# A change to a kernel

A Trainium2 kernel in Tile. Each change is traced through the code before it is run; then its result is given, and at the end why.

## The inputs

From the reference program:

~~~python
D_MODEL = 1024
BATCH = 1
SEQ = 512
DEPTH = 1
PLE_DIM = 256
D_FF = 4 * D_MODEL
EPS = 1e-6
RET_HEADS = 4
RET_DK = 128
RET_DV = 256
RET_CHUNK = 128
RET_QK = RET_HEADS * RET_DK
RET_V = RET_HEADS * RET_DV
ATT_PATTERNS = ((128, 1), (512, 4), (2048, 16))
N_GROUPS = len(ATT_PATTERNS)
ATT_HEADS = 4
ATT_HD = 128
ATT_W = ATT_HEADS * ATT_HD
ROPE_THETA = 10000.0
N_BRANCH = 2
IN_SIZES = (RET_QK, RET_QK, RET_V, RET_V,
            N_GROUPS * ATT_W, N_GROUPS * ATT_W, N_GROUPS * ATT_W,
            N_BRANCH * D_MODEL)
D_IN = int(sum(IN_SIZES))
IN_OFFSETS = tuple(int(o) for o in np.cumsum(IN_SIZES)[:-1])
kernel_name = "hybrid_gated_retention_dilated_attn_block"
_drawn_inputs = setup_inputs
def setup_inputs(seed: int = 0) -> dict:
    key = jax.random.key(seed)
    ks = jax.random.split(key, 20)
    f32 = jnp.float32
    def nrm(k, shape, scale):
        return jax.random.normal(k, shape, f32) * scale
    def gain(k, shape):
        return 1.0 + 0.02 * jax.random.normal(k, shape, f32)
    return {
        "x": nrm(ks[0], (BATCH, SEQ, D_MODEL), 1.0),
        "p": nrm(ks[1], (DEPTH, BATCH, SEQ, PLE_DIM), 1.0),
        "w_in": nrm(ks[2], (DEPTH, D_MODEL, D_IN), D_MODEL ** -0.5),
        "b_gate": nrm(ks[3], (DEPTH, N_BRANCH * D_MODEL), 0.01),
        "g_mix": gain(ks[4], (DEPTH, D_MODEL)),
        "q_gain": gain(ks[5], (DEPTH, N_GROUPS, ATT_HD)),
        "k_gain": gain(ks[6], (DEPTH, N_GROUPS, ATT_HD)),
        "ret_gn": gain(ks[7], (DEPTH, RET_V)),
        "w_ret_out": nrm(ks[8], (DEPTH, RET_V, D_MODEL), RET_V ** -0.5),
        "w_att_out": nrm(ks[9], (DEPTH, ATT_W, D_MODEL), ATT_W ** -0.5),
        "w_o": nrm(ks[10], (DEPTH, D_MODEL, D_MODEL), D_MODEL ** -0.5),
        "g_mlp": gain(ks[11], (DEPTH, D_MODEL)),
        "w_up": nrm(ks[12], (DEPTH, D_MODEL, D_FF), D_MODEL ** -0.5),
        "w_down": nrm(ks[13], (DEPTH, D_FF, D_MODEL), D_FF ** -0.5),
        "g_ple": gain(ks[14], (DEPTH, D_MODEL)),
        "w_ple_proj": nrm(ks[15], (DEPTH, PLE_DIM, D_MODEL), PLE_DIM ** -0.5),
        "w_ple_gate": nrm(ks[16], (DEPTH, D_MODEL, D_MODEL), D_MODEL ** -0.5),
    }
def setup_inputs(seed=0):
    import zlib
    import numpy as np
    out = dict(_drawn_inputs(seed))
    spreads = {}
    factors = {'b_gate': 28.29,
     'g_mix': 4.202,
     'q_gain': 39.781,
     'k_gain': 39.525,
     'ret_gn': 21.755,
     'g_mlp': 12.223,
     'g_ple': 200.0,
     'p': 8.0,
     'w_ple_proj': 8.0,
     'w_ple_gate': 8.0}
    for name, (base, spread) in spreads.items():
        noise = np.random.default_rng([zlib.crc32(name.encode()), seed]).standard_normal(out[name].shape)
        drawn = base * np.exp(spread * noise) if base else spread * noise
        out[name] = __import__('jax').numpy.asarray(drawn.astype(out[name].dtype))
    for name, factor in factors.items():
        out[name] = (out[name] * factor).astype(out[name].dtype)
    return out
~~~

## The kernel

This version passes the check below. Parts that the changes do not touch are left out, as marked.

~~~python
from contextlib import ExitStack
import numpy as np
import concourse.bacc as bacc
import concourse.bass as bass
import concourse.tile as tile
from concourse import mybir
from concourse.bass_utils import run_bass_kernel_spmd
from concourse.masks import make_identity
F32 = mybir.dt.float32
F32R = mybir.dt.float32r
AF = mybir.ActivationFunctionType
ALU = mybir.AluOpType
AX = mybir.AxisListType
P = 128
S = 512
D = 1024
NT = S // P
KD = D // P
DFF = 4 * D
NF = DFF // 512
H = 4
HD = 128
NG = 3
DIL = 4
EPS = 1e-6
SCALE = HD ** -0.5
NEG = -3.0e38
WARM = 10
GG = (2, 4)
RQ, RK, RV, RG = 0, 512, 1024, 2048
AQ, AK, AV = 3072, 4608, 6144
GR, GA = 7680, 8704
def shape_constants():
    f = np.float32
    pos = np.arange(S, dtype=f)
    lin = np.arange(64, dtype=f) * f(1 / 63)
    ret = (1 / (10000.0 ** lin.astype(np.float64)).astype(f)).astype(f)
    rope = np.power(10000.0, (-np.arange(0, HD, 2, dtype=f) / f(HD)).astype(np.float64)).astype(f)
    cst = np.zeros((2, S, 2, HD), f)
    for n, fr in enumerate((rope, ret)):
        ang = (pos[:, None] * fr[None]).astype(np.float64)
        c, s = np.cos(ang).astype(f), np.sin(ang).astype(f)
        cst[n, :, 0] = np.concatenate([c, c], 1)
        cst[n, :, 1] = np.concatenate([-s, s], 1)
    i, j = np.arange(P)[:, None], np.arange(P)[None]
    mask = np.full((P, 4 * P), NEG, f)
    mask[:, 0:P][j >= i] = 0.0
    mask[:, P : 2 * P][j <= i] = 0.0
    mask[:, 2 * P : 3 * P][j <= i] = 0.0
    mask[:, 3 * P :][(j <= i) & ((i - j) % 4 == 0)] = 0.0
    log_g = np.log1p(-np.exp2(-5.0 - np.arange(H, dtype=np.float64)))
    dec = np.zeros((P, 2 * H + 1, P), f)
    for h in range(H):
        dec[:, h] = np.where(i <= j, np.exp(log_g[h] * np.maximum(j - i, 0)) * HD ** -0.5, 0.0)
        dec[:, H + h] = np.exp(log_g[h] * (j + 1))
        dec[:, 2 * H, h] = np.exp(log_g[h] * (P - 1 - i[:, 0])) * HD ** -0.5
    return {"c_rot": cst.reshape(2 * S, 2 * HD), "c_mask": mask, "c_dec": dec.reshape(P, -1)}
CHUNK_DECAY = [float(np.exp(P * np.log1p(-np.exp2(-5.0 - h)))) for h in range(H)]
def R(ap):
    return ap.bitcast(F32R)
class Block:
    def __init__(self, ctx, tc, a):
        self.tc, self.nc, self.a = tc, tc.nc, a
        pool = lambda n, b, **k: ctx.enter_context(tc.tile_pool(name=n, bufs=b, **k))
        self.const = pool("const", 1)
        self.wraw = pool("wraw", 6)
# ... lines 67 to 69 left out
        self.tabp = pool("tabp", 4)
        self.sm = pool("sm", 8)
        self.psg = pool("psg", 4, space=bass.MemoryType.PSUM)
        self.psa = pool("psa", 4, space=bass.MemoryType.PSUM)
        self.dram = pool("dram", 1, space=bass.MemoryType.DRAM)
# ... lines 75 to 78 left out
        self.done = set()
        self.pinned = False
        self.hook = None
        self.plan, self.raws, self.loaded, self.used = [], [], [], 0
    def later(self, lag, fn, key=None):
        self.queue.append((self.clock + lag, fn, key))
    def pop(self, i):
        _, fn, key = self.queue.pop(i)
        fn()
        if key is not None:
            self.done.add(key)
    def tick(self):
        self.clock += 1
        for i, (ready, _, _) in enumerate(self.queue):
            if ready <= self.clock:
                self.pop(i)
                return
    def force(self, key):
        while key not in self.done:
            self.pop(0)
    def nm(self, s):
        self.n += 1
        return f"{s}{self.n}"
    def big(self, s="b"):
        return self.bigp.tile([P, 4, 512], F32, tag="big", name=self.nm(s))
    def tmp(self, s="t"):
        return self.tmpp.tile([P, 512], F32, tag="tmp", name=self.nm(s))
    def small(self, w, s="s"):
        return self.sm.tile([P, w], F32, tag=f"sm{w}", name=self.nm(s))
    def bank(self, s="pa"):
        return self.psa.tile([P, 512], F32, tag="psa", name=self.nm(s))
    def gbank(self, s="pg"):
        return self.psg.tile([P, 512], F32, tag="psg", name=self.nm(s))
    def evac(self, out, in_, scale=None):
# ... lines 113 to 119 left out
    AHEAD = 2
    def plan_rows(self, w, c0, nk, r0=0):
        for u in range(nk // 2):
            self.plan.append((w[r0 + 256 * u : r0 + 256 * (u + 1), c0 : c0 + 512], None))
    def plan_seven(self, w, r0):
# ... lines 125 to 136 left out
        for u in range(2):
            self.plan.append(((q(0, 0, u), q(0, 1, u)), None))
    def plan_cols(self, w, c0, nk):
        for u in range(nk // 4):
            self.plan.append((w[512 * u : 512 * (u + 1), c0 : c0 + 256], None))
    def fetch(self, n):
        while len(self.raws) < min(len(self.plan), n):
            src, g0 = self.plan[len(self.raws)]
            add = None
            if isinstance(src, tuple):
                src, add = src[0], src[1:]
            if src is None:
                self.raws.append((self.raws[add[0]][0], add[1]))
                continue
            raw = self.wraw.tile([P, 1024], F32, tag="raw", name=self.nm("raw"))
            k = src.shape[0] // P
            raw = raw.rearrange("p (k n) -> p k n", k=k)
            rows = lambda v: v.rearrange("(k p) n -> p k n", p=P)
            self.nc.sync.dma_start(raw, rows(src))
            if add is not None:
                g0 = self.wraw.tile([P, 1024], F32, tag="raw", name=self.nm("raw2")).rearrange("p (k n) -> p k n", k=k)
                self.nc.sync.dma_start(g0, rows(add[0]))
            self.raws.append((raw, g0))
    def ahead(self, n):
        while len(self.loaded) < min(len(self.plan), self.used + n):
            i = len(self.loaded)
            self.fetch(i + 1)
            raw, g0 = self.raws[i]
            src = self.plan[i][0]
            if isinstance(src, tuple) and src[0] is None:
                self.nc.vector.tensor_tensor(raw, raw, self.raws[g0][0], op=ALU.subtract)
                g0 = None
            elif isinstance(src, tuple):
                self.nc.vector.tensor_tensor(raw, raw, g0, op=ALU.add)
                g0 = None
            self.loaded.append(self.split_unit(raw, g0))
    def units(self, n):
        self.ahead(n + (0 if self.pinned else self.AHEAD))
        out = self.loaded[self.used : self.used + n]
        self.used += n
        return out
    def split_unit(self, raw, g0):
        nc = self.nc
        k = raw.shape[1]
        hi = self.wsp.tile([P, 1024], F32, tag="whi", name=self.nm("whi")).rearrange("p (k n) -> p k n", k=k)
        lo = self.wsp.tile([P, 1024], F32, tag="wlo", name=self.nm("wlo")).rearrange("p (k n) -> p k n", k=k)
        if g0 is None:
            for i in range(k) if self.pinned else [slice(0, k)]:
                if self.hook is not None:
                    self.hook(i)
                self.pin(nc.scalar.activation(R(hi[:, i]), raw[:, i], AF.Copy))
                nc.vector.tensor_tensor(R(lo[:, i]), raw[:, i], hi[:, i], op=ALU.subtract)
        else:
            for i in range(k):
                g = self.gcol[:, g0 + i : g0 + i + 1]
                self.pin(nc.scalar.activation(R(hi[:, i]), raw[:, i], AF.Copy, scale=g))
                nc.vector.scalar_tensor_tensor(R(lo[:, i]), raw[:, i], g, hi[:, i], op0=ALU.mult, op1=ALU.subtract)
        return R(hi), R(lo)
    def cols_gemm_halves(self, act, nk, consume, need):
        banks = [self.gbank() for _ in range(4)]
        nu = nk // 4
        us = self.units(2 * nu)
        for half in range(2):
# ... lines 200 to 202 left out
            for n in range(4):
# ... lines 204 to 211 left out
                if half == 1:
                    consume(n, banks[n])
    def mm3(self, ps, sh, sl, mh, ml, first, last, more=False):
        t = self.nc.tensor
        t.matmul(ps, sh, mh, start=first, stop=False, skip_group_check=more)
        t.matmul(ps, sh, ml, start=False, stop=False, skip_group_check=more)
        t.matmul(ps, sl, mh, start=False, stop=last, skip_group_check=more)
    def rows_gemm(self, act, nk, consume, perm=False, group=2, need=None, halves=False):
        banks = [None] * NT
        nu = nk // 2
        for u0 in range(0, nu, group):
            us = self.units(min(group, nu - u0))
            for t in range(NT):
                if need is not None:
                    need(t)
                if u0 == 0:
                    banks[t] = self.gbank()
                cols = [slice(0, 512)] if not (halves and t == NT - 1) else [slice(0, 256), slice(256, 512)]
                for c in cols:
                    if c.start:
                        banks[t] = self.gbank()
                    for u, (wh, wl) in enumerate(us):
                        for k in range(2):
                            kk = 2 * (u0 + u) + k
                            sh, sl = self.stat(act, kk, t, perm)
                            self.mm3(banks[t][:, c], sh, sl, wh[:, k, c], wl[:, k, c], kk == 0, kk == nk - 1)
                        if u0 + u < nu - 1:
                            self.tick()
                    if u0 + len(us) == nu:
                        if len(cols) > 1:
                            consume(t, banks[t], c)
                        else:
                            consume(t, banks[t])
                        self.tick()
# ... lines 246 to 251 left out
    def cols_gemm(self, act, nk, consume):
        banks = [self.gbank(), self.gbank()]
        nu = nk // 4
        us = self.units(nu)
        for n in range(2):
            for u, (wh, wl) in enumerate(us):
                for k in range(4):
# ... lines 259 to 265 left out
                    if k % 2:
                        self.tick()
    def pin(self, ins):
        if self.pinned:
            self.tc.keep_in_program_order(ins)
    def rstd(self, ss, w, count):
        v, r = self.small(w, "v"), self.small(w, "r")
        self.nc.vector.tensor_scalar(v, ss, 1.0 / count, EPS, op0=ALU.mult, op1=ALU.add)
        self.nc.gpsimd.tensor_tensor(r, v, self.mhalf[:, :w], op=ALU.pow)
        return r
    def split_T(self, src, t, gcol, c, dst):
        nc = self.nc
        for part in src:
            n = part.shape[1] // P
            ps = self.bank("pt")
            for k in range(n):
                nc.tensor.transpose(ps[:, k * P : (k + 1) * P], part[:, k * P : (k + 1) * P], self.ident)
            for k in range(n):
                if gcol is None:
                    break
                i, o = ps[:, k * P : (k + 1) * P], slice(t * P, (t + 1) * P)
                kk = c + k
                g = gcol(kk)
                hi, lo = dst[0][kk // 4][:, kk % 4, o], dst[1][kk // 4][:, kk % 4, o]
                nc.scalar.activation(R(hi), i, AF.Copy, scale=g)
                nc.vector.scalar_tensor_tensor(R(lo), i, g, hi, op0=ALU.mult, op1=ALU.subtract)
            if gcol is None:
                pv = ps.rearrange("p (k t) -> p k t", k=4)
                hi, lo = (d[c // 4][:, :, t * P : (t + 1) * P] for d in dst)
                self.pin(nc.scalar.activation(R(hi), pv, AF.Copy))
                nc.vector.tensor_tensor(R(lo), pv, hi, op=ALU.subtract)
            c += n
    def norm_T(self, x, t, goff, dst, key, lag):
        nc = self.nc
        ss = self.small(2, "ss")
        for h in range(2):
            j = self.tmp("j")
            self.pin(nc.scalar.activation(j, x[:, h * 512 : (h + 1) * 512], AF.Square, accum_out=ss[:, h : h + 1]))
        s1 = self.small(1, "s1")
        nc.vector.tensor_tensor(s1, ss[:, 0:1], ss[:, 1:2], op=ALU.add)
        r = self.rstd(s1, 1, D)
        for h in range(2):
            y = self.tmp("y")
            nc.vector.tensor_scalar(y, x[:, h * 512 : (h + 1) * 512], r, None, op0=ALU.mult)
            gain = None if goff is None else lambda k: self.gcol[:, goff + k : goff + k + 1]
            self.later(lag, lambda y=y, h=h: self.split_T([y], t, gain, 4 * h, dst), (key, t, h))
    def new_act(self, nbig, s):
        return ([self.big(s + "h") for _ in range(nbig)], [self.big(s + "l") for _ in range(nbig)])
    def setup(self):
        nc, a = self.nc, self.a
        self.gcol = self.const.tile([P, 48], F32, name="gcol")
        nc.sync.dma_start(self.gcol, a["vec_cols"])
        xr = [self.big("xr") for _ in range(2)]
        self.x_cols = [xr[k // 4][:, k % 4] for k in range(KD)]
        for u in range(KD // 2):
            src, _ = self.plan[u]
            raw = self.wraw.tile([P, 1024], F32, tag="raw", name=self.nm("raw")).rearrange("p (k n) -> p k n", k=2)
            for k in range(2):
                c = slice((2 * u + k) * P, (2 * u + k + 1) * P)
                nc.sync.dma_start(self.x_cols[2 * u + k], a["x_cols"][c])
                nc.sync.dma_start(raw[:, k], src[k * P : (k + 1) * P])
            self.raws.append((raw, None))
        self.x_tiles = []
        xb = [self.big("x") for _ in range(2)]
        for t in range(NT):
            v = xb[t // 2].rearrange("p (t c) n -> p t (c n)", t=2)[:, t % 2]
            nc.sync.dma_start(v, a["x"][0, t * P : (t + 1) * P])
            self.x_tiles.append(v)
        self.ident = self.const.tile([P, P], F32, name="ident")
        make_identity(nc, self.ident)
        warm = self.tmp("warm")
        nc.vector.memset(warm, 0.0)
        wb, wps = warm.bitcast(mybir.dt.bfloat16), self.bank("warm")
        for _ in range(WARM):
            nc.tensor.matmul(wps, wb[:, :P], wb[:, :512], start=True, stop=True)
        self.mhalf = self.const.tile([P, H], F32, name="mhalf")
        nc.gpsimd.memset(self.mhalf, -0.5)
    def load_tables(self):
# ... lines 344 to 349 left out
        mg = self.big("mg")
        self.mask = mg[:, 0]
        nc.sync.dma_start(self.mask, a["c_mask"])
        gv = mg.rearrange("p a b -> p (a b)")[:, 512:].rearrange("p (n w) -> p n w", n=4)
        for n, name in enumerate(("q_gain", "k_gain")):
            g = a[name][0]
            nc.sync.dma_start(gv[:, 2 * n], bass.AP(tensor=g.tensor, offset=g.offset, ap=[[0, P], [1, NG * HD]]))
            for half in range(2):
                nc.sync.dma_start(
                    gv[:, 2 * n + 1].rearrange("p (g e) -> p g e", g=NG)[:, :, half * 64 : half * 64 + 64],
                    bass.AP(tensor=g.tensor, offset=g.offset + 64 * (1 - half), ap=[[0, P], [HD, NG], [1, 64]]))
        self.gains = gv
    def first_panel(self, consume):
        nc = self.nc
# ... lines 364 to 370 left out
        self.pinned = True
# ... lines 372 to 375 left out
        self.pinned = False
        banks = [self.gbank() for _ in range(NT)]
        def part(t, k):
            wh, wl = us[k // 2]
            sh, sl = self.stat(self.hT, k, t, False)
            self.mm3(banks[t], sh, sl, wh[:, k % 2], wl[:, k % 2], k == 0, k == KD - 1)
        for k in range(KD // 2):
            for t in range(NT):
                part(t, k)
        self.token_factors()
        for t in range(NT):
            for k in range(KD // 2, KD):
                part(t, k)
            consume(t, banks[t])
            self.ahead(1 + t // 2)
            self.tick()
    def embed(self):
        nc = self.nc
        pT = self.big("pT")
        raw = self.big("praw")[:, 0:2]
        nc.sync.dma_start(raw, self.a["p_cols"].rearrange("(k p) t -> p k t", p=P))
        hi, lo = pT[:, 0:2], pT[:, 2:4]
        nc.scalar.activation(R(hi), raw, AF.Copy)
        nc.vector.tensor_tensor(R(lo), raw, hi, op=ALU.subtract)
        self.pp_dram = self.dram.tile([S, D], F32, name="pp_dram", tag="pp_dram")
        for half in range(2):
            def store(t, ps):
                o = self.tmp("pp")
                self.evac(o, ps)
                nc.sync.dma_start(self.pp_dram[t * P : (t + 1) * P, 512 * half : 512 * (half + 1)], o)
            self.rows_gemm(([hi], [lo]), 2, store)
    def token_factors(self):
        nc = self.nc
        ss = self.small(NT, "ss")
        for t in range(NT):
            j = self.big("j").rearrange("p a b -> p (a b)")[:, :D] if t == 0 else j
            nc.scalar.activation(j, self.x_tiles[t], AF.Square, accum_out=ss[:, t : t + 1])
        v = self.small(NT, "v")
        self.r = self.const.tile([P, NT], F32, name="r")
        nc.vector.tensor_scalar(v, ss, 1.0 / D, EPS, op0=ALU.mult, op1=ALU.add)
        nc.gpsimd.tensor_tensor(self.r, v, self.mhalf[:, :NT], op=ALU.pow)
        d = self.dram.tile([S, 1], F32, name="r_dram", tag="r_dram")
        nc.sync.dma_start(d.rearrange("(t p) c -> p (t c)", p=P), self.r)
        self.r_perm = self.const.tile([P, NT], F32, name="r_perm")
        nc.sync.dma_start(self.r_perm, d.rearrange("(l r) c -> l (r c)", r=DIL))
    def spread_factors(self):
        ps = self.bank("pc")
        for t in range(NT):
            self.nc.tensor.transpose(ps[:, t * P : (t + 1) * P], self.r[:, t : t + 1].to_broadcast([P, P]), self.ident)
        self.r_free = self.tabp.tile([P, S], F32, tag="tab", name="r_free")
        self.nc.scalar.activation(self.r_free, ps, AF.Copy)
    def rotate(self, zn, C, Sn):
        nc = self.nc
        t1, t2, o = self.tmp("ro"), self.tmp("ro"), self.tmp("ro")
        v4 = lambda ap: ap.rearrange("p (h e) -> p h e", h=H)
        bc = lambda ap, w: ap.unsqueeze(1).to_broadcast([P, H, w])
        nc.vector.tensor_tensor(v4(t1), v4(zn), bc(C, HD), op=ALU.mult)
        for half in range(2):
            o0, i0 = half * 64, 64 - half * 64
            nc.vector.tensor_tensor(v4(t2)[:, :, o0 : o0 + 64], v4(zn)[:, :, i0 : i0 + 64],
                                    bc(Sn[:, o0 : o0 + 64], 64), op=ALU.mult)
        nc.vector.tensor_tensor(o, t1, t2, op=ALU.add)
        return o
    def heads_T(self, rots, perm, lag):
        out = self.big("hT")
        def head(h):
# ... lines 442 to 451 left out
    def tables(self, g, n):
        C = self.tabp.tile([P, NT, HD], F32, tag="tab", name=self.nm("C"))
        Sn = self.tabp.tile([P, NT, HD], F32, tag="tab", name=self.nm("S"))
# ... lines 455 to 459 left out
    def att_proj(self, g, n):
        nc = self.nc
        lazy = g == 0 and n == 0
        tabs = [] if lazy else [self.tables(g, n)]
        rots = []
        def consume(t, ps):
            ss = self.small(H, "ss")
            j = self.tmp("j")
            zn = self.tmp("zn")
            nc.scalar.activation(zn, ps, AF.Copy, scale=self.r[:, t : t + 1])
            ps = zn
            for h in range(H):
                c = slice(h * HD, (h + 1) * HD)
                nc.scalar.activation(j[:, c], ps[:, c], AF.Square, accum_out=ss[:, h : h + 1])
            r = self.rstd(ss, H, HD)
            nc.vector.tensor_tensor(zn.rearrange("p (h e) -> p h e", h=H), zn.rearrange("p (h e) -> p h e", h=H),
                                    r.unsqueeze(2).to_broadcast([P, H, HD]), op=ALU.mult)
            if not tabs:
                tabs.append(self.tables(g, n))
            C, Sn = tabs[0]
            rots.append(self.rotate(zn, C[:, t], Sn[:, t]))
        if lazy:
            self.first_panel(consume)
        else:
            self.rows_gemm(self.hT, KD, consume)
        return self.heads_T(rots, g > 0, 12)
    def v_proj(self, perm):
        v = self.big("v")
        r = self.r_perm if perm else self.r
        self.rows_gemm(self.hT, KD, lambda t, ps: self.evac(v[:, t], ps, r[:, t : t + 1]), perm=perm)
        return v
# ... lines 491 to 504 left out
    def transpose4(self, e):
        ps = self.bank("pe")
        for k in range(4):
            self.nc.tensor.transpose(ps[:, k * P : (k + 1) * P], e[:, k * P : (k + 1) * P], self.ident)
        pT = self.tmp("pT")
        self.evac(pT, ps)
        return pT
    def attention(self, g):
        nc = self.nc
        qT = self.att_proj(g, 0)
        kT = self.att_proj(g, 1)
        v = self.v_proj(g > 0)
        oT = self.big("oT")
        st = self.const.tile([P, NT, 2, H], F32, name=f"st{g}")
        def scores(r):
# ... lines 520 to 559 left out
    def to_strided(self, st):
        nc = self.nc
        d = self.dram.tile([S, 2 * H], F32, name="st_dram", tag="st_dram")
        nc.sync.dma_start(d.rearrange("(a u) c -> u a c", u=P), st.rearrange("p a k h -> p a (k h)"))
        out = self.const.tile([P, NT, 2, H], F32, name="st0p")
        nc.sync.dma_start(out.rearrange("p r k h -> p (r k h)"), d.rearrange("(l r) c -> l (r c)", r=DIL))
        return out
    def merge(self, groups, oh, ol):
        nc = self.nc
        groups[0] = (groups[0][0], self.to_strided(groups[0][1]))
        t3 = lambda s: self.sm.tile([P, NT, H], F32, tag="sm16", name=self.nm(s))
# ... lines 571 to 591 left out
        cs = []
        for g in range(NG):
            c = t3("c")
            nc.vector.tensor_tensor(c, es[g], inv, op=ALU.mult)
            cs.append(c)
        accs = [None] * H
        nat = lambda ap: ap.rearrange("p (l r) -> p r l", r=DIL)
        def weigh(h, g):
            self.force(("att", g, NT - 1))
            ps = self.bank("pc")
            for r in range(DIL):
                nc.tensor.transpose(ps[:, r * P : (r + 1) * P],
                                    cs[g][:, r, h : h + 1].to_broadcast([P, P]), self.ident)
            t = self.tmp("mt")
            nc.vector.tensor_tensor(t, groups[g][0][:, h], ps, op=ALU.mult)
            if g == 0:
                accs[h] = t
                return
            n = self.tmp("mt")
            nc.vector.tensor_tensor(n, accs[h], t, op=ALU.add)
            accs[h] = n
            if g == NG - 1:
                av = n.rearrange("p (r l) -> p r l", r=DIL)
                nc.scalar.activation(R(nat(oh[:, h])), av, AF.Copy)
                nc.vector.tensor_tensor(R(nat(ol[:, h])), av, nat(oh[:, h]), op=ALU.subtract)
        for h in range(H):
            for g in range(NG):
                self.later(8, lambda h=h, g=g: weigh(h, g), ("O", h, g))
    def ret_proj(self, extra=None):
        rots = []
        def consume(t, ps):
            z = self.tmp("rz")
            self.nc.scalar.activation(z, ps, AF.Copy, scale=self.r[:, t : t + 1])
            rots.append(self.rotate(z, self.rc[:, 1, t, :HD], self.rc[:, 1, t, HD:]))
            if extra is not None:
                extra(t, rots[t])
        self.rows_gemm(self.hT, KD, consume)
        return self.heads_T(rots, False, 7)
    def retention(self):
        nc = self.nc
        v4 = lambda ap: ap.rearrange("p (h e) -> p h e", h=H)
        inner = self.tabp.tile([P, H, P], F32, tag="tab", name="inner")
        qdec = self.tabp.tile([P, H, P], F32, tag="tab", name="qdec")
        kdec = self.const.tile([P, H], F32, name="kdec")
# ... lines 636 to 639 left out
        def decayed(t, k):
            if t < NT - 1:
                nc.vector.tensor_tensor(v4(kd[:, t]), v4(k), kdec.unsqueeze(2).to_broadcast([P, H, HD]), op=ALU.mult)
# ... lines 643 to 649 left out
        A = ([], [])
        for pr in range(2):
            v = self.v_proj(False)
            G = self.big("G")
            def consume(t, ps):
                s = self.tmp("sg")
                r = self.r[:, t : t + 1]
                nc.scalar.activation(s, ps, AF.Sigmoid, scale=r)
                nc.vector.scalar_tensor_tensor(G[:, t], ps, r, s, op0=ALU.mult, op1=ALU.mult)
# ... lines 659 to 706 left out
    def mix(self, A, O):
        nc = self.nc
        mx = self.new_act(2, "m")
        self.spread_factors()
        for c in range(0, 4, 2):
            parts = {}
            for br, act, nk, bo in (("a", O, H, 40), ("r", A, KD, 32)):
                for cc in (c, c + 1):
                    sg = []
                    def gate(n, ps):
                        s = self.tmp("gs")
                        b = bo + 2 * cc + n
                        nc.vector.tensor_tensor(s, ps, self.r_free, op=ALU.mult)
                        nc.scalar.activation(s, s, AF.Sigmoid, bias=self.gcol[:, b : b + 1])
                        sg.append(s)
# ... lines 722 to 756 left out
        hi, lo, src = w(U[0][j]), w(U[1][j]), z[:, 1:8].rearrange("p a b -> p (a b)")
        nc.scalar.activation(R(hi), src, AF.Copy)
        nc.vector.tensor_tensor(R(lo), src, hi, op=ALU.subtract)
    def seven_gemm(self, U, xs, ready):
        nc = self.nc
        LEFT = {1: 3, 2: 4, 3: 0, 4: 6, 5: 1, 6: 5, 7: 2}
        banks = {}
        def product(m, bank, u, first, last):
            (wh, wl), = self.units(1)
            for p in range(2):
                if first:
                    banks[bank, p] = self.gbank() if m in (3, 4) else self.bank("pb")
                ps = banks[bank, p]
                for k in range(2):
                    kk = 2 * u + k
                    c = slice(LEFT[m] * 256 + p * P, LEFT[m] * 256 + (p + 1) * P)
                    sh, sl = (R(U[i][kk].rearrange("p a b -> p (a b)")[:, c]) for i in range(2))
                    self.mm3(ps, sh, sl, wh[:, k], wl[:, k], first and k == 0, last and k == 1, m != bank)
                self.tick()
        X = lambda i, j, p: xs[2 * i + p][:, 512 * j : 512 * (j + 1)]
        def acc(x, v, op=ALU.add):
            nc.vector.tensor_tensor(x, x, v, op=op)
        for u in range(2):
            for m in (4, 3, 5):
                product(m, m, u, u == 0, u == 1)
        m4 = []
        for p in range(2):
            t = self.tmp("m4")
            nc.scalar.activation(t, banks[4, p], AF.Copy)
            m4.append(t)
            acc(X(0, 1, p), banks[3, p])
            acc(X(0, 1, p), banks[5, p], ALU.subtract)
        for u in range(2):
            product(2, 4, u, False, u == 1)
        for p in range(2):
            acc(X(1, 0, p), banks[4, p])
            acc(X(1, 1, p), banks[4, p], ALU.subtract)
        for u in range(2):
            product(1, 1, u, u == 0, u == 1)
        for p in range(2):
            acc(m4[p], banks[1, p])
            acc(X(0, 0, p), m4[p])
            acc(X(1, 1, p), m4[p])
        for u in range(2):
            product(7, 5, u, False, u == 1)
        for p in range(2):
            acc(X(0, 0, p), banks[5, p])
            if ready is not None:
                ready(p)
        for u in range(2):
            product(6, 3, u, False, u == 1)
        for p in range(2):
            acc(X(1, 1, p), banks[3, p])
            if ready is not None:
                ready(2 + p)
    def tail(self, mx):
        nc, a = self.nc, self.a
        xb = [self.big("x1") for _ in range(2)]
        xs = [xb[t // 2].rearrange("p (t c) n -> p t (c n)", t=2)[:, t % 2] for t in range(NT)]
        for t in range(NT):
            nc.sync.dma_start(xs[t], a["x"][0, t * P : (t + 1) * P])
        def add(half):
            def f(t, ps):
                v = xs[t][:, half * 512 : (half + 1) * 512]
                nc.vector.tensor_tensor(v, v, ps, op=ALU.add)
            return f
        self.rows_gemm(mx, KD, add(0))
        h2 = self.new_act(2, "h2")
        def last(t, ps):
            add(1)(t, ps)
            self.norm_T(xs[t], t, 16, h2, "h2", 5)
        self.rows_gemm(mx, KD, last, group=4)
        h3 = None
        for f in range(NF // 2):
            U = [[self.big("uh") for _ in range(4)], [self.big("ul") for _ in range(4)]]
            Z = {}
            def act(b, j, ps):
                r = self.tmp("ur")
                nc.scalar.activation(r, ps, AF.Relu)
# ... lines 836 to 857 left out
            ready = None
            if f == NF // 2 - 1:
                h3 = self.new_act(2, "h3")
                ready = lambda t: self.norm_T(xs[t], t, 24, h3, "h3", 2 if t < 2 else 0)
            self.seven_gemm(U, xs, ready)
        out = self.a["out"][0]
        for half in range(2):
            def fin(t, ps, i=slice(0, 512)):
                s, o = self.tmp("fs"), self.tmp("fo")
                c = slice(half * 512 + i.start, half * 512 + i.stop)
                nc.scalar.activation(s[:, i], ps[:, i], AF.Sigmoid)
                nc.vector.tensor_tensor(o[:, i], s[:, i], pp[half][:, t, i], op=ALU.mult)
                nc.vector.tensor_tensor(s[:, i], o[:, i], xs[t][:, c], op=ALU.add)
                nc.sync.dma_start(out[t * P : (t + 1) * P, c], s[:, i])
            self.rows_gemm(h3, KD, fin, need=lambda t: self.force(("h3", t, 1)), group=GG[half], halves=half == 1)
    def make_plan(self):
        a, w = self.a, self.w_in
        for g in range(NG):
            for c in (AQ, AK, AV):
                self.plan_rows(w, c + 512 * g, KD)
            if g == 0:
                for half in range(2):
                    self.plan_rows(a["w_ple_proj"][0], 512 * half, 2)
        for c in (RQ, RK, RV, RG, RV + 512, RG + 512):
            self.plan_rows(w, c, KD)
        self.plan_mix()
        for half in range(2):
            self.plan_rows(a["w_o"][0], 512 * half, KD)
        for f in range(NF // 2):
            for jj in range(2):
                for b in range(2):
                    self.plan_cols(a["w_up"][0], 512 * (2 * f + b) + 256 * jj, KD)
            self.plan_seven(a["w_down"][0], 1024 * f)
        for half in range(2):
            self.plan_rows(a["w_ple_gate"][0], 512 * half, KD)
    def run(self):
        self.w_in = self.a["w_in"][0]
# ... lines 895 to 897 left out
        groups = []
# ... lines 899 to 904 left out
        A = self.retention()
        mx = self.mix(A, ([oh], [ol]))
        self.tail(mx)
        assert self.used == len(self.plan) and not self.queue
_INS = ["x", "w_in", "q_gain", "k_gain", "w_ret_out", "w_att_out", "w_o", "w_up", "w_down", "w_ple_proj", "w_ple_gate"]
def kernel(**inputs):
    nc = bacc.Bacc("TRN2", target_bir_lowering=False, num_devices=1, dynamic_dma_scratch_size=4096)
    data = {n: np.ascontiguousarray(inputs[n]) for n in _INS}
    data.update(shape_constants())
    data["x_cols"] = np.ascontiguousarray(inputs["x"][0].T)
    data["p_cols"] = np.ascontiguousarray(inputs["p"][0, 0].T)
    data["vec_cols"] = np.ascontiguousarray(np.concatenate(
        [inputs[n][0] for n in ("g_mix", "ret_gn", "g_mlp", "g_ple", "b_gate")]).reshape(-1, P).T)
    arrays, aps = {}, {}
    for n, v in data.items():
        arrays[f"in_{n}"] = v
        aps[n] = nc.dram_tensor(f"in_{n}", v.shape, mybir.dt.from_np(v.dtype), kind="ExternalInput").ap()
    aps["out"] = nc.dram_tensor("out_0", (1, S, D), F32, kind="ExternalOutput").ap()
    with tile.TileContext(nc) as tc:
        with ExitStack() as ctx:
            Block(ctx, tc, aps).run()
    r = run_bass_kernel_spmd(nc, [arrays], core_ids=[0])
    return r.results[0]["out_0"]
~~~

## The check

Each version is built for the chip and then run in the instruction-level simulator with its race detector on. The run must end, and the outputs must be finite and agree with the reference within bounds. A version can fail by a data race, a semaphore race, a deadlock, NaN or inf, wrong values, a read of memory that it has not written, or a refusal by the build. The simulator fills memory that was never written with NaN and refuses most reads of bytes that still belong to an earlier tile. Tile gives a tile its slot at its first write; tiles of one tag take their slots in the order in which the code first writes them, while other ready work may be reordered; a deadlock over slots is found when the kernel is built.

## Change 1, to the kernel above

~~~diff
--- before.py
+++ after.py
@@ -154,8 +154,7 @@
             rows = lambda v: v.rearrange("(k p) n -> p k n", p=P)
             self.nc.sync.dma_start(raw, rows(src))
             if add is not None:
-                g0 = self.wraw.tile([P, 1024], F32, tag="raw", name=self.nm("raw2")).rearrange("p (k n) -> p k n", k=k)
-                self.nc.sync.dma_start(g0, rows(add[0]))
+                self.nc.gpsimd.dma_start(raw, rows(add[0]), accum_op=ALU.add)
             self.raws.append((raw, g0))
     def ahead(self, n):
         while len(self.loaded) < min(len(self.plan), self.used + n):
@@ -165,9 +164,6 @@
             src = self.plan[i][0]
             if isinstance(src, tuple) and src[0] is None:
                 self.nc.vector.tensor_tensor(raw, raw, self.raws[g0][0], op=ALU.subtract)
-                g0 = None
-            elif isinstance(src, tuple):
-                self.nc.vector.tensor_tensor(raw, raw, g0, op=ALU.add)
                 g0 = None
             self.loaded.append(self.split_unit(raw, g0))
     def units(self, n):
@@ -223,7 +219,7 @@
             us = self.units(min(group, nu - u0))
             for t in range(NT):
                 if need is not None:
-                    need(t)
+                    need(t, u0)
                 if u0 == 0:
                     banks[t] = self.gbank()
                 cols = [slice(0, 512)] if not (halves and t == NT - 1) else [slice(0, 256), slice(256, 512)]
@@ -309,12 +305,33 @@
             nc.vector.tensor_scalar(y, x[:, h * 512 : (h + 1) * 512], r, None, op0=ALU.mult)
             gain = None if goff is None else lambda k: self.gcol[:, goff + k : goff + k + 1]
             self.later(lag, lambda y=y, h=h: self.split_T([y], t, gain, 4 * h, dst), (key, t, h))
+    def gain_row(self, name):
+        out = []
+        for h in range(2):
+            g = self.a[name][0]
+            t = self.tabp.tile([P, 512], F32, tag="tab", name=self.nm("gr"))
+            self.nc.sync.dma_start(t, bass.AP(tensor=g.tensor, offset=g.offset + 512 * h, ap=[[0, P], [1, 512]]))
+            out.append(t)
+        return out
+    def gain_T(self, x, t, h, gain, dst, key, lag):
+        y = self.tmp("y")
+        self.nc.vector.tensor_tensor(y, x[:, h * 512 : (h + 1) * 512], gain[h], op=ALU.mult)
+        self.later(lag, lambda: self.split_T([y], t, None, 4 * h, dst), (key, t, h))
+    def mean_squares(self, x, v):
+        nc = self.nc
+        ss = self.small(2, "ss")
+        for h in range(2):
+            j = self.tmp("j")
+            nc.scalar.activation(j, x[:, h * 512 : (h + 1) * 512], AF.Square, accum_out=ss[:, h : h + 1])
+        s1 = self.small(1, "s1")
+        nc.vector.tensor_tensor(s1, ss[:, 0:1], ss[:, 1:2], op=ALU.add)
+        nc.vector.tensor_scalar(v, s1, 1.0 / D, EPS, op0=ALU.mult, op1=ALU.add)
     def new_act(self, nbig, s):
         return ([self.big(s + "h") for _ in range(nbig)], [self.big(s + "l") for _ in range(nbig)])
     def setup(self):
         nc, a = self.nc, self.a
-        self.gcol = self.const.tile([P, 48], F32, name="gcol")
-        nc.sync.dma_start(self.gcol, a["vec_cols"])
+        self.gcol = self.const.tile([P, 32], F32, name="gcol")
+        nc.scalar.dma_start(self.gcol, a["vec_cols"])
         xr = [self.big("xr") for _ in range(2)]
         self.x_cols = [xr[k // 4][:, k % 4] for k in range(KD)]
         for u in range(KD // 2):
@@ -331,10 +348,12 @@
             v = xb[t // 2].rearrange("p (t c) n -> p t (c n)", t=2)[:, t % 2]
             nc.sync.dma_start(v, a["x"][0, t * P : (t + 1) * P])
             self.x_tiles.append(v)
+        self.fetch(6)
         self.ident = self.const.tile([P, P], F32, name="ident")
         make_identity(nc, self.ident)
         warm = self.tmp("warm")
         nc.vector.memset(warm, 0.0)
+        nc.scalar.activation(warm[:, 500:501], warm[:, 501:502], AF.Copy)
         wb, wps = warm.bitcast(mybir.dt.bfloat16), self.bank("warm")
         for _ in range(WARM):
             nc.tensor.matmul(wps, wb[:, :P], wb[:, :512], start=True, stop=True)
@@ -351,13 +370,9 @@
         self.mask = mg[:, 0]
         nc.sync.dma_start(self.mask, a["c_mask"])
         gv = mg.rearrange("p a b -> p (a b)")[:, 512:].rearrange("p (n w) -> p n w", n=4)
-        for n, name in enumerate(("q_gain", "k_gain")):
-            g = a[name][0]
-            nc.sync.dma_start(gv[:, 2 * n], bass.AP(tensor=g.tensor, offset=g.offset, ap=[[0, P], [1, NG * HD]]))
-            for half in range(2):
-                nc.sync.dma_start(
-                    gv[:, 2 * n + 1].rearrange("p (g e) -> p g e", g=NG)[:, :, half * 64 : half * 64 + 64],
-                    bass.AP(tensor=g.tensor, offset=g.offset + 64 * (1 - half), ap=[[0, P], [HD, NG], [1, 64]]))
+        g = a["rot_gains"]
+        nc.sync.dma_start(mg.rearrange("p a b -> p (a b)")[:, 512:],
+                          bass.AP(tensor=g.tensor, offset=g.offset, ap=[[0, P], [1, 4 * NG * HD]]))
         self.gains = gv
     def first_panel(self, consume):
         nc = self.nc
@@ -382,21 +397,26 @@
         for k in range(KD // 2):
             for t in range(NT):
                 part(t, k)
+        self.pinned = True
         self.token_factors()
+        self.ahead(2)
+        self.pinned = False
         for t in range(NT):
             for k in range(KD // 2, KD):
                 part(t, k)
             consume(t, banks[t])
-            self.ahead(1 + t // 2)
             self.tick()
-    def embed(self):
-        nc = self.nc
-        pT = self.big("pT")
+    def embed_operands(self):
+        nc = self.nc
+        self.pT = pT = self.big("pT")
         raw = self.big("praw")[:, 0:2]
         nc.sync.dma_start(raw, self.a["p_cols"].rearrange("(k p) t -> p k t", p=P))
         hi, lo = pT[:, 0:2], pT[:, 2:4]
         nc.scalar.activation(R(hi), raw, AF.Copy)
         nc.vector.tensor_tensor(R(lo), raw, hi, op=ALU.subtract)
+    def embed(self):
+        nc = self.nc
+        hi, lo = self.pT[:, 0:2], self.pT[:, 2:4]
         self.pp_dram = self.dram.tile([S, D], F32, name="pp_dram", tag="pp_dram")
         for half in range(2):
             def store(t, ps):
@@ -409,21 +429,18 @@
         ss = self.small(NT, "ss")
         for t in range(NT):
             j = self.big("j").rearrange("p a b -> p (a b)")[:, :D] if t == 0 else j
-            nc.scalar.activation(j, self.x_tiles[t], AF.Square, accum_out=ss[:, t : t + 1])
+            self.pin(nc.scalar.activation(j, self.x_tiles[t], AF.Square, accum_out=ss[:, t : t + 1]))
         v = self.small(NT, "v")
         self.r = self.const.tile([P, NT], F32, name="r")
         nc.vector.tensor_scalar(v, ss, 1.0 / D, EPS, op0=ALU.mult, op1=ALU.add)
         nc.gpsimd.tensor_tensor(self.r, v, self.mhalf[:, :NT], op=ALU.pow)
-        d = self.dram.tile([S, 1], F32, name="r_dram", tag="r_dram")
+        d = self.r_dram = self.dram.tile([S, 1], F32, name="r_dram", tag="r_dram")
         nc.sync.dma_start(d.rearrange("(t p) c -> p (t c)", p=P), self.r)
         self.r_perm = self.const.tile([P, NT], F32, name="r_perm")
         nc.sync.dma_start(self.r_perm, d.rearrange("(l r) c -> l (r c)", r=DIL))
     def spread_factors(self):
-        ps = self.bank("pc")
-        for t in range(NT):
-            self.nc.tensor.transpose(ps[:, t * P : (t + 1) * P], self.r[:, t : t + 1].to_broadcast([P, P]), self.ident)
         self.r_free = self.tabp.tile([P, S], F32, tag="tab", name="r_free")
-        self.nc.scalar.activation(self.r_free, ps, AF.Copy)
+        self.nc.sync.dma_start(self.r_free, self.r_dram.rearrange("t c -> c t").to_broadcast([P, S]))
     def rotate(self, zn, C, Sn):
         nc = self.nc
         t1, t2, o = self.tmp("ro"), self.tmp("ro"), self.tmp("ro")
@@ -513,6 +530,8 @@
         nc = self.nc
         qT = self.att_proj(g, 0)
         kT = self.att_proj(g, 1)
+        if g == 0:
+            self.embed_operands()
         v = self.v_proj(g > 0)
         oT = self.big("oT")
         st = self.const.tile([P, NT, 2, H], F32, name=f"st{g}")
@@ -594,16 +613,24 @@
             c = t3("c")
             nc.vector.tensor_tensor(c, es[g], inv, op=ALU.mult)
             cs.append(c)
-        accs = [None] * H
+        wide = self.tmp("cw")[:, : NG * H * NT]
+        for g in range(NG):
+            nc.vector.tensor_copy(wide[:, g * H * NT : (g + 1) * H * NT].rearrange("p (h r) -> p r h", h=H), cs[g])
+        ps = self.bank("pc")
+        nc.tensor.transpose(ps[: NG * H * NT, :P], wide, self.ident)
+        turned = self.tmp("ct")[: NG * H * NT, :P]
+        nc.scalar.activation(turned, ps[: NG * H * NT, :P], AF.Copy)
+        cd = self.dram.tile([NG * H, S], F32, name="c_dram", tag="c_dram")
+        nc.sync.dma_start(cd.rearrange("a (r l) -> (a r) l", r=DIL), turned)
+        accs, spread = [None] * H, {}
         nat = lambda ap: ap.rearrange("p (l r) -> p r l", r=DIL)
+        def load(h, g):
+            c = spread[h, g] = self.tmp("cb")
+            nc.sync.dma_start(c, cd[g * H + h : g * H + h + 1].to_broadcast([P, S]))
         def weigh(h, g):
             self.force(("att", g, NT - 1))
-            ps = self.bank("pc")
-            for r in range(DIL):
-                nc.tensor.transpose(ps[:, r * P : (r + 1) * P],
-                                    cs[g][:, r, h : h + 1].to_broadcast([P, P]), self.ident)
             t = self.tmp("mt")
-            nc.vector.tensor_tensor(t, groups[g][0][:, h], ps, op=ALU.mult)
+            nc.vector.tensor_tensor(t, groups[g][0][:, h], spread.pop((h, g)), op=ALU.mult)
             if g == 0:
                 accs[h] = t
                 return
@@ -614,9 +641,16 @@
                 av = n.rearrange("p (r l) -> p r l", r=DIL)
                 nc.scalar.activation(R(nat(oh[:, h])), av, AF.Copy)
                 nc.vector.tensor_tensor(R(nat(ol[:, h])), av, nat(oh[:, h]), op=ALU.subtract)
-        for h in range(H):
-            for g in range(NG):
-                self.later(8, lambda h=h, g=g: weigh(h, g), ("O", h, g))
+        items = [(h, g) for h in range(H) for g in range(NG)]
+        for i, (h, g) in enumerate(items):
+            if i == 0:
+                for p in items[:3]:
+                    self.later(4, lambda p=p: load(*p))
+            def step(i=i, h=h, g=g):
+                weigh(h, g)
+                if i + 3 < len(items):
+                    load(*items[i + 3])
+            self.later(8, step, ("O", h, g))
     def ret_proj(self, extra=None):
         rots = []
         def consume(t, ps):
@@ -710,7 +744,7 @@
         self.spread_factors()
         for c in range(0, 4, 2):
             parts = {}
-            for br, act, nk, bo in (("a", O, H, 40), ("r", A, KD, 32)):
+            for br, act, nk, bo in (("a", O, H, 24), ("r", A, KD, 16)):
                 for cc in (c, c + 1):
                     sg = []
                     def gate(n, ps):
@@ -757,7 +791,7 @@
         hi, lo, src = w(U[0][j]), w(U[1][j]), z[:, 1:8].rearrange("p a b -> p (a b)")
         nc.scalar.activation(R(hi), src, AF.Copy)
         nc.vector.tensor_tensor(R(lo), src, hi, op=ALU.subtract)
-    def seven_gemm(self, U, xs, ready):
+    def seven_gemm(self, U, xs, f, ready):
         nc = self.nc
         LEFT = {1: 3, 2: 4, 3: 0, 4: 6, 5: 1, 6: 5, 7: 2}
         banks = {}
@@ -774,8 +808,13 @@
                     self.mm3(ps, sh, sl, wh[:, k], wl[:, k], first and k == 0, last and k == 1, m != bank)
                 self.tick()
         X = lambda i, j, p: xs[2 * i + p][:, 512 * j : 512 * (j + 1)]
-        def acc(x, v, op=ALU.add):
-            nc.vector.tensor_tensor(x, x, v, op=op)
+        def acc(i, j, p, v, sign=0):
+            t, x = 2 * i + p, X(i, j, p)
+            c = sign * NT + t
+            nc.vector.scalar_tensor_tensor(x, v, f[:, c : c + 1], x, op0=ALU.mult, op1=ALU.add)
+        def done(i, j, p):
+            if ready is not None:
+                ready(2 * i + p, j)
         for u in range(2):
             for m in (4, 3, 5):
                 product(m, m, u, u == 0, u == 1)
@@ -784,31 +823,31 @@
             t = self.tmp("m4")
             nc.scalar.activation(t, banks[4, p], AF.Copy)
             m4.append(t)
-            acc(X(0, 1, p), banks[3, p])
-            acc(X(0, 1, p), banks[5, p], ALU.subtract)
+            acc(0, 1, p, banks[3, p])
+            acc(0, 1, p, banks[5, p], 1)
+            done(0, 1, p)
         for u in range(2):
             product(2, 4, u, False, u == 1)
         for p in range(2):
-            acc(X(1, 0, p), banks[4, p])
-            acc(X(1, 1, p), banks[4, p], ALU.subtract)
+            acc(1, 0, p, banks[4, p])
+            done(1, 0, p)
+            acc(1, 1, p, banks[4, p], 1)
         for u in range(2):
             product(1, 1, u, u == 0, u == 1)
         for p in range(2):
-            acc(m4[p], banks[1, p])
-            acc(X(0, 0, p), m4[p])
-            acc(X(1, 1, p), m4[p])
+            nc.vector.tensor_tensor(m4[p], m4[p], banks[1, p], op=ALU.add)
+            acc(0, 0, p, m4[p])
+            acc(1, 1, p, m4[p])
         for u in range(2):
             product(7, 5, u, False, u == 1)
         for p in range(2):
-            acc(X(0, 0, p), banks[5, p])
-            if ready is not None:
-                ready(p)
+            acc(0, 0, p, banks[5, p])
+            done(0, 0, p)
         for u in range(2):
             product(6, 3, u, False, u == 1)
         for p in range(2):
-            acc(X(1, 1, p), banks[3, p])
-            if ready is not None:
-                ready(2 + p)
+            acc(1, 1, p, banks[3, p])
+            done(1, 1, p)
     def tail(self, mx):
         nc, a = self.nc, self.a
         xb = [self.big("x1") for _ in range(2)]
@@ -820,12 +859,22 @@
                 v = xs[t][:, half * 512 : (half + 1) * 512]
                 nc.vector.tensor_tensor(v, v, ps, op=ALU.add)
             return f
-        self.rows_gemm(mx, KD, add(0))
+        g2, g3 = self.gain_row("g_mlp"), self.gain_row("g_ple")
         h2 = self.new_act(2, "h2")
+        v2 = self.const.tile([P, NT], F32, name="v2")
+        f2 = self.const.tile([P, 2 * NT], F32, name="f2")
+        r3 = self.const.tile([P, NT], F32, name="r3")
+        def first(t, ps):
+            add(0)(t, ps)
+            self.gain_T(xs[t], t, 0, g2, h2, "h2", 5)
         def last(t, ps):
             add(1)(t, ps)
-            self.norm_T(xs[t], t, 16, h2, "h2", 5)
+            self.gain_T(xs[t], t, 1, g2, h2, "h2", 3)
+            self.mean_squares(xs[t], v2[:, t : t + 1])
+        self.rows_gemm(mx, KD, first)
         self.rows_gemm(mx, KD, last, group=4)
+        nc.vector.reciprocal(f2[:, :NT], v2)
+        nc.vector.tensor_scalar(f2[:, NT:], f2[:, :NT], -1.0, None, op0=ALU.mult)
         h3 = None
         for f in range(NF // 2):
             U = [[self.big("uh") for _ in range(4)], [self.big("ul") for _ in range(4)]]
@@ -858,18 +907,31 @@
             ready = None
             if f == NF // 2 - 1:
                 h3 = self.new_act(2, "h3")
-                ready = lambda t: self.norm_T(xs[t], t, 24, h3, "h3", 2 if t < 2 else 0)
-            self.seven_gemm(U, xs, ready)
+                halves = [0] * NT
+                def ready(t, j):
+                    self.gain_T(xs[t], t, j, g3, h3, "h3", 2 if (t < 2 or j == 0) else 0)
+                    halves[t] += 1
+                    if halves[t] == 2:
+                        v = self.small(1, "v")
+                        self.mean_squares(xs[t], v)
+                        nc.gpsimd.tensor_tensor(r3[:, t : t + 1], v, self.mhalf[:, :1], op=ALU.pow)
+            if f == NF // 2 - 1:
+                order = self.tc.manual_schedule(engines={nc.scalar.engine, nc.vector.engine})
+                order.__enter__()
+            self.seven_gemm(U, xs, f2, ready)
         out = self.a["out"][0]
         for half in range(2):
+            def need(t, u0):
+                self.force(("h3", t, 0 if u0 < 2 and half == 0 else 1))
             def fin(t, ps, i=slice(0, 512)):
                 s, o = self.tmp("fs"), self.tmp("fo")
                 c = slice(half * 512 + i.start, half * 512 + i.stop)
-                nc.scalar.activation(s[:, i], ps[:, i], AF.Sigmoid)
+                nc.scalar.activation(s[:, i], ps[:, i], AF.Sigmoid, scale=r3[:, t : t + 1])
                 nc.vector.tensor_tensor(o[:, i], s[:, i], pp[half][:, t, i], op=ALU.mult)
                 nc.vector.tensor_tensor(s[:, i], o[:, i], xs[t][:, c], op=ALU.add)
                 nc.sync.dma_start(out[t * P : (t + 1) * P, c], s[:, i])
-            self.rows_gemm(h3, KD, fin, need=lambda t: self.force(("h3", t, 1)), group=GG[half], halves=half == 1)
+            self.rows_gemm(h3, KD, fin, need=need, group=GG[half], halves=half == 1)
+        order.__exit__(None, None, None)
     def make_plan(self):
         a, w = self.a, self.w_in
         for g in range(NG):
@@ -906,15 +968,20 @@
         mx = self.mix(A, ([oh], [ol]))
         self.tail(mx)
         assert self.used == len(self.plan) and not self.queue
-_INS = ["x", "w_in", "q_gain", "k_gain", "w_ret_out", "w_att_out", "w_o", "w_up", "w_down", "w_ple_proj", "w_ple_gate"]
+_INS = ["x", "w_in", "g_mlp", "g_ple", "w_ret_out", "w_att_out", "w_o", "w_up", "w_down", "w_ple_proj", "w_ple_gate"]
 def kernel(**inputs):
     nc = bacc.Bacc("TRN2", target_bir_lowering=False, num_devices=1, dynamic_dma_scratch_size=4096)
     data = {n: np.ascontiguousarray(inputs[n]) for n in _INS}
     data.update(shape_constants())
+    qk = []
+    for n in ("q_gain", "k_gain"):
+        g = inputs[n][0].reshape(NG, 2, HD // 2)
+        qk += [g.reshape(-1), g[:, ::-1].reshape(-1)]
+    data["rot_gains"] = np.ascontiguousarray(np.concatenate(qk)[None])
     data["x_cols"] = np.ascontiguousarray(inputs["x"][0].T)
     data["p_cols"] = np.ascontiguousarray(inputs["p"][0, 0].T)
     data["vec_cols"] = np.ascontiguousarray(np.concatenate(
-        [inputs[n][0] for n in ("g_mix", "ret_gn", "g_mlp", "g_ple", "b_gate")]).reshape(-1, P).T)
+        [inputs[n][0] for n in ("g_mix", "ret_gn", "b_gate")]).reshape(-1, P).T)
     arrays, aps = {}, {}
     for n, v in data.items():
         arrays[f"in_{n}"] = v
~~~

### Trace

1. The hunks, in order.
- `fetch`/`ahead`: the second `wraw` tile and the DVE add become a gpsimd DMA with `accum_op=ALU.add` into `raw`.
- `rows_gemm`: `need(t, u0)`.
- New `gain_row` (tag `tab`), `gain_T` (tag `tmp`), `mean_squares`.
- `setup`: `gcol` has 32 columns and is loaded from the ACT queue; `fetch(6)`; a small ACT copy on `warm`.
- `load_tables`: one broadcast of `rot_gains`.
- `first_panel`: `token_factors` and `ahead(2)` are pinned.
- `embed` is split, so `pT` and `praw` (tag `big`) come earlier. `spread_factors` reads `r_dram`.
- `merge`: coefficients go through one transpose, `c_dram` and broadcast loads.
- `mix`: offsets 24 and 16.
- `seven_gemm`: scaled `acc`, earlier `done` calls.
- `tail`: row factors applied late, `ready(t, j)`, and `manual_schedule` over ACT and DVE.
- `kernel`: new host arrays.

2. Accumulating DMA. Could the add meet the plain load in flight? Both write the same bytes of the tile `raw`, and Tile orders two such DMA writes by completion semaphore. The Trainium skill's page on DMA allows accumulation only from GpSimd and asks for that wait; both hold. `g0` stays None for these units, and the `src[0] is None` units still subtract `self.raws[g0][0]` from `raw`.

3. `gcol`. g_mix takes 8 columns, ret_gn 8, b_gate 16, total 32. The b_gate halves start at 16 and 24, formerly 32 and 40. The gains at 16 and 24 are now read as rows through `gain_row`. `rot_gains` has 4·384 = 1536 floats: q, q swapped, k, k swapped, as `gv` expects. Closed.

4. `first_panel`. Units 0..3 are used, so `ahead(2)` splits 4 and 5, which `fetch(6)` loaded into the last two of six `wraw` slots. Their hi/lo slots can come from us[0] and us[1], whose last reads are in the first loop of `part`. Those matmuls need nothing from the pinned work.

5. `merge` layout. `wide` column g·16+h·4+r turns into partition g·16+h·4+r of 48; `c_dram` row g·4+h holds r·128+l, the layout the old transposes gave. Loads 0..2 precede step 0 in the queue with lag 4 against 8, and step i loads i+3. Every `spread.pop` finds its key if the ("att", ...) entries precede the steps; those lines are left out, as is the size of `tmp`. `r_free[p, s]` is r[s], as before.

6. Late normalisation. Is it right to scale the MLP by `f2` = 1/v? The printed Relu is followed by left-out lines; with a squared Relu, the factor r² leaves the product. Each `acc` scales by the target token tile's column t = 2i+p, with columns 4..7 holding the negative. X(0,1) is complete after banks 3 and 5, X(1,0) after bank 4, X(0,0) after product 7, X(1,1) after product 6. `mean_squares` runs at each tile's second `done`. `r3` scales the Sigmoid input. The values are consistent on the printed lines.

7. `need`. Half 0 with u0=0 uses k=0..3, so ("h3", t, 0) suffices; u0=2 forces ("h3", t, 1). All eight keys are popped before the final assert.

8. PSUM slots in the last `seven_gemm`. `self.psa = pool("psa", 4, ...)`. Products 3 and 4 use `gbank`; 5 and 1 use `self.bank("pb")`, tag `psa`. The deferred `split_T` also takes `self.bank("pt")` from `psa`. Formerly `ready` came only after product 7, when banks 1 had been read and banks 5 had no further matmul. Now it comes earlier. Does the live set still fit four?

9. The ticks by hand, with the clock at 0 after the twelve ticks of products 4, 3, 5, long enough to drain a few older entries. Live in `psa`: banks[5,0] and banks[5,1], which product 7 still accumulates into.
- `done(0, 1, p)`: entries A (t=0) and B (t=1), lag 2, ready at 2.
- `product(2, 4, ...)`, two calls with two ticks each: tick 2 pops A, tick 3 pops B, tick 4 nothing. Each `pt` is the third live bank, evacuated without any further condition.
- `done(1, 0, p)`: j is 0, so lag 2; C (t=2) and D (t=3), ready at 6.
- `product(1, 1, 0, ...)`: p=0 takes banks[1,0] and ticks to 5. p=1 takes banks[1,1] and ticks to 6, which pops C.
At that point 5/0, 5/1, 1/0 and 1/1 hold all four slots, and C asks for a fifth.

10. What can free a slot for C? Banks[1,0] is last read by `nc.vector.tensor_tensor(m4[p], m4[p], banks[1, p], op=ALU.add)`, after both calls of product 1. Banks[5,p] is read last by `acc(0, 0, p, banks[5, p])`, after product 7. Both are DVE instructions later in the code than C's DVE line `nc.vector.tensor_tensor(R(lo), pv, hi, op=ALU.subtract)`.

11. Can the scheduler step round it? PE is free to run product 1's second unit before C's transposes. But `manual_schedule(engines={nc.scalar.engine, nc.vector.engine})` is entered just before this call and, by its name and arguments, keeps ACT and DVE in written order. C's subtract must then run before the `m4` add. The subtract needs C's transposes; they need a `psa` slot; the slot needs the `m4` add. The cycle closes. D, popped at tick 7, has the same shape. ACT is stuck likewise: its evacuation of C precedes later weight splits.

12. Is an escape left by an older queue entry? One popped ahead of C could push it to tick 7, still inside product 1; only several leftovers would push it into product 7. Twelve earlier ticks make that unlikely.

13. Ranking. The arithmetic, layouts and DMA orders close. The `psa` demand of five tiles in four slots, with DVE held to written order, is a cycle through waits and should be met at build time, before any value is computed. What remains unsure is how strictly the manual order binds, and the left-out lines. The forecast is a deadlock over slots.

Verdict before the run: it deadlocks (chance of passing: 21 in 100).

### Result

The version deadlocked.

~~~text
DeadlockException: Deadlock detected!
Tile pt1525_7687 (needed by I-7688, InstMatmult from kernel.py::278) is waiting for a slot of tag 'psa' of pool 'psa' (bufs=4); all of that tag's slots are held by pb1497_7530, pb1498_7537, pb1523_7673, pb1524_7680.
Tile raw1571_7872 (needed by I-7873, InstDMACopy from kernel.py::155) is waiting for a slot of tag 'raw' of pool 'wraw' (bufs=6); all of that tag's slots are held by raw1526_7694, raw1530_7726, raw1533_7745, raw1548_7790, raw1552_7815, raw1568_7866.
If the tiles on a line above must be live at the same time, raise bufs= for their tag or give some of them another tag.
  line 990, in kernel: with tile.TileContext(nc) as tc:
~~~

## Trying a fix

Steps 9 and 10 hold: pb1497 and pb1498 are banks[5, p], pb1523 and pb1524 banks[1, p], and pt1525 is entry C. A repair can leave psa room for the early split_T: product 1 can take the psg slots that banks[4, p] have just left.

~~~diff
--- before.py
+++ after.py
@@ -800,5 +800,5 @@
             for p in range(2):
                 if first:
-                    banks[bank, p] = self.gbank() if m in (3, 4) else self.bank("pb")
+                    banks[bank, p] = self.gbank() if m in (1, 3, 4) else self.bank("pb")
                 ps = banks[bank, p]
                 for k in range(2):
~~~

Before product 1, both reads of each banks[4, p] are already written, so psg holds two banks of 3 and two of 1, exactly four. Product 1 then waits only for DVE work earlier in the code. In psa two slots stay for transposes beside banks[5, p], whatever the tick. The manual order of ACT and DVE stays. Remaining risks are the unprinted sizes of tmp and wsp, and wrong values that the deadlock hid. Chance of passing: 82 in 100.

The patched version passed the check.

The run confirms that `product(1, 1, ...)` on `psg` clears the deadlock, and that the unprinted sizes of `tmp` and `wsp` suffice; the patched version was not run on a chip. The patch cures the fault. It gives up an overlap, for every `f`: product 1 must wait until banks[4, p] are read. "both reads of each banks[4, p]" is wrong: there are three, with the ACT copy into `m4`. "waits only for DVE work" omits ACT's copy and weight splits.

## Why change 1 failed

The rule comes from the message: the tiles of one tag that are live together must fit its `bufs`, unless a holder can be released without the tile that waits. Before the change, `ready` first ran after product 7, when banks[1, p] and banks[5, p] had been read, so every `split_T` of the last `seven_gemm` found room in `psa`.

On a chip. The build stops while the instructions are being ordered, so no program exists and nothing reaches a chip.

The trace in hindsight. Steps 8 to 11 decided the case, and steps 8 to 10 hold. The result settles the doubt of step 12: no leftover entry moved C past product 1. Step 11 read the strictness of `manual_schedule` from its name and arguments; the message does not confirm that mechanism, and the patched version keeps the call. Steps 4, 5 and 6 rested partly on left-out lines (the units used in `first_panel`, the `tmp` size, the square after the Relu); the patched version leaves these parts unchanged and passes. The trace did not foresee the `wraw` line except as ACT being held before later weight splits.

To carry over. When deferred work that takes a PSUM tile is queued earlier inside a routine with long-lived accumulators, count the ticks to the pop, list the tiles of that tag live there, and check whether any can be released by an instruction that does not stand behind the new work, by a dependency or in a fixed engine order. If work or an accumulator moves to another pool, repeat the count there.
